# A change to a kernel

A Trainium2 kernel in raw Bass. Each change is traced through the code before it is run; then its result is given, and at the end why.

## The inputs

From the reference program:

~~~python
D_MODEL = 1024
BATCH = 1
SEQ = 512
DEPTH = 1
GLA_HEADS = 4
GLA_DK = 128
GLA_DV = 256
GLA_GATE_RANK = 16
GLA_GATE_NORM = 16.0
GLA_CHUNK = 64
SWA_HEADS = 16
SWA_KV_HEADS = 4
SWA_HEAD_DIM = 64
SWA_WINDOW = 128
SWA_BLOCK = 128
ROPE_THETA = 500000.0
ROPE_DIM = SWA_HEAD_DIM // 4
PEER_HEADS = 8
PEER_NKEYS = 128
PEER_EXPERTS = PEER_NKEYS * PEER_NKEYS
PEER_QDIM = 256
PEER_TOPK = 16
PEER_TOKEN_BLOCK = 128
NORM_EPS = 1e-6
GLA_KW = GLA_HEADS * GLA_DK
GLA_VW = GLA_HEADS * GLA_DV
SWA_QW = SWA_HEADS * SWA_HEAD_DIM
SWA_KVW = SWA_KV_HEADS * SWA_HEAD_DIM
IN_SPLITS = (GLA_KW, GLA_KW, GLA_VW, GLA_VW, GLA_GATE_RANK, SWA_QW, SWA_KVW, SWA_KVW, D_MODEL, D_MODEL)
IN_WIDTH = sum(IN_SPLITS)
IN_SPLIT_POINTS = tuple(int(v) for v in np.cumsum(IN_SPLITS)[:-1])
DEPTH_2 = 2
N_MIXERS = 2
GDN_K_HEADS = 8
GDN_V_HEADS = 16
GDN_HEAD_K = 128
GDN_HEAD_V = 128
GDN_CONV = 4
GDN_CHUNK = 64
GDN_QK = GDN_K_HEADS * GDN_HEAD_K
GDN_V = GDN_V_HEADS * GDN_HEAD_V
SC_CONV = 3
def setup_inputs(seed=0):
    out = dict(first_inputs(seed))
    for name, value in second_inputs(seed + 1).items():
        if name != "x":
            out[name + "_2"] = value
    return out
def setup_inputs(seed=0):
    import zlib
    import numpy as np
    out = dict(_drawn_inputs(seed))
    spreads = {}
    factors = {'gla_norm_g': 4.431,
     'q_norm_g': 8.0,
     'k_norm_g': 8.0,
     'attn_sinks': 8.0,
     'norm_ffn_g': 8.0}
    for name, (base, spread) in spreads.items():
        noise = np.random.default_rng([zlib.crc32(name.encode()), seed]).standard_normal(out[name].shape)
        drawn = base * np.exp(spread * noise) if base else spread * noise
        out[name] = __import__('jax').numpy.asarray(drawn.astype(out[name].dtype))
    for name, factor in factors.items():
        out[name] = (out[name] * factor).astype(out[name].dtype)
    return out
~~~

## The kernel

This version passes the check below. Parts that the changes do not touch are left out, as marked.

~~~python
from contextlib import ExitStack
import numpy as np
import concourse.bass as bass
from concourse import mybir
F32 = mybir.dt.float32
F32R = mybir.dt.float32r
U32 = mybir.dt.uint32
ALU = mybir.AluOpType
ACT = mybir.ActivationFunctionType
AX_X = mybir.AxisListType.X
P = 128
T = 512
NT = T // P
D = 1024
KD = D // P
EPS = 1e-6
C = 64
NCH = T // C
# ... lines 19 to 28 left out
GF_AT = 128
SWA_GATE = 7
SC_TILES = 16
TAIL = 4
TOP = 224 * 1024 - 128
NEG = -1e30
def mm3(pe, out, lhs, rhs, start, stop):
    (lh, ll), (rh, rl) = lhs, rhs
    pe.matmul(out, lh, rh, start=start, stop=False)
    pe.matmul(out, lh, rl, start=False, stop=False)
    return pe.matmul(out, ll, rh, start=False, stop=stop)
# ... lines 40 to 42 left out
def steps(eng, n, body):
    body(0)
    with eng.Fori(1, n - 1) as i:
        body(i)
    body(n - 1)
def flat(ap):
    return ap.rearrange("p a b -> p (a b)")
class Phase:
    def __init__(self, nc, tag):
        self.nc, self.tag, self.ctx, self.sems = nc, tag, ExitStack(), []
# ... lines 53 to 59 left out
    def sb(self, name, shape, dt=F32):
        return self.ctx.enter_context(self.nc.sbuf_tensor(f"{self.tag}_{name}", shape, dt))
    def psum(self, name="ps"):
        return self.ctx.enter_context(self.nc.psum_tensor(f"{self.tag}_{name}", [P, 8, 512], F32))
    def sem(self, name):
        self.sems.append(self.nc.alloc_semaphore(f"{self.tag}_{name}"))
        return self.sems[-1]
class Ahead:
    def __init__(self, nc, tag, below, shape, src):
        size = int(np.prod(shape[1:])) * 4
        at = TOP - below * 1024
        self.raw = nc.alloc_sbuf_tensor_at(f"{tag}_first_raw", shape, F32, offset=at + 2 * size)
        self.wh = nc.alloc_sbuf_tensor_at(f"{tag}_first_wh", shape, F32R, offset=at)
        self.wl = nc.alloc_sbuf_tensor_at(f"{tag}_first_wl", shape, F32R, offset=at + size)
        self.src = src
        self.raw_in, self.w_hi, self.w_lo = (nc.alloc_semaphore(f"{tag}_first_{n}") for n in ("raw_in", "w_hi", "w_lo"))
class GlaFirst:
    def __init__(self, nc, w_dram, glr_dram):
        self.raw = nc.alloc_sbuf_tensor_at("gla_raw", [P, KD, GLA_COLS], F32, offset=TOP - 24 * 1024)
        self.gh = nc.alloc_sbuf_tensor_at("gla_gh", [P, KD, P], F32R, offset=TOP - 81 * 1024)
        self.gl = nc.alloc_sbuf_tensor_at("gla_gl", [P, KD, P], F32R, offset=TOP - 77 * 1024)
        self.glr = nc.alloc_sbuf_tensor_at("gla_glr", [P, KD, GLA_R], F32, offset=TOP - 73 * 1024)
        self.w_dram, self.glr_dram = w_dram, glr_dram
        self.raw_in, self.glr_in, self.zeroed = (nc.alloc_semaphore(f"gla_first_{n}") for n in ("raw_in", "glr_in", "zeroed"))
class GateFirst:
    def __init__(self, nc, w_dram):
        shape = [P, KD, P]
        self.raw = [nc.alloc_sbuf_tensor_at(f"swa_raw{u}", shape, F32, offset=TOP - (12 - 4 * u) * 1024) for u in range(2)]
        self.wh = nc.alloc_sbuf_tensor_at("swa_wh0", shape, F32R, offset=TOP - 36 * 1024)
        self.wl = nc.alloc_sbuf_tensor_at("swa_wl0", shape, F32R, offset=TOP - 32 * 1024)
        self.src = [w_dram[f, 0][:, 0] for f in range(2)]
        self.w_in = [nc.alloc_semaphore(f"swa_first_w_in{u}") for u in range(2)]
        self.w_hi, self.w_lo, self.gate_mm = (nc.alloc_semaphore(f"swa_first_{n}") for n in ("w_hi", "w_lo", "gate_mm"))
class GfFirst:
    def __init__(self, nc, ba_dram, w_dram):
        self.ba = nc.alloc_sbuf_tensor_at("gf_ba", [P, KD, P], F32, offset=TOP - GF_AT - 8 * 1024)
        self.bah = nc.alloc_sbuf_tensor_at("gf_bah", [P, KD, P], F32R, offset=TOP - GF_AT - 24 * 1024)
        self.bal = nc.alloc_sbuf_tensor_at("gf_bal", [P, KD, P], F32R, offset=TOP - GF_AT - 4 * 1024)
        self.raw = nc.alloc_sbuf_tensor_at("gf_raw0", [P, KD, 2 * P], F32, offset=TOP - GF_AT - 32 * 1024)
        self.ba_dram, self.w_dram = ba_dram, w_dram
        self.ba_in, self.ba_hi, self.ba_lo, self.raw_in = (nc.alloc_semaphore(f"gf_first_{n}") for n in ("ba_in", "ba_hi", "ba_lo", "raw_in"))
class GdnFirst:
    def __init__(self, nc):
        shape = [P, 4, P]
# ... lines 104 to 110 stand in the diff
        gain = ph.sb("gain", [P, D])
        ss, ms, rt, rs = (ph.sb(n, [P, NT]) for n in ("ss", "ms", "rt", "rs"))
        ps = ph.psum()
# ... lines 114 to 120 left out
        with nc.Block() as block:
            @block.sync
            def _(sp):
                for n in range(0, NT, 2):
                    sp.dma_start(x[:, n, :], x_dram[rows(n), :]).then_inc(x_in[n], 16)
                sp.dma_start(ident[:], ident_dram).then_inc(ident_in, 16)
                sp.dma_start(first.glr[:], first.glr_dram).then_inc(first.glr_in, 16)
                sp.dma_start(first.raw[:], first.w_dram).then_inc(first.raw_in, 16)
# ... lines 129 to 173 left out
def gla(nc, hh, hl, oa, ident, drams, first, nxt):
    w_dram, glr_dram, gk2_dram, bgk_dram, gain_dram, tri_dram, reset_dram = drams
    with Phase(nc, "gla") as ph:
        weights = [P, KD, GLA_COLS]
        wh = nc.alloc_sbuf_tensor_at("gla_wh", weights, F32R, offset=TOP - 72 * 1024)
        wl = nc.alloc_sbuf_tensor_at("gla_wl", weights, F32R, offset=TOP - 48 * 1024)
        raw, raw_in, gh, gl, glr, glr_in = first.raw, first.raw_in, first.gh, first.gl, first.glr, first.glr_in
# ... lines 181 to 188 left out
        reset = ph.sb("reset", [P, T])
# ... lines 190 to 203 left out
        S = ph.sb("S", [P, NCH, GLA_DV])
# ... lines 205 to 211 left out
        ps = ph.psum()
        small_in, gain_in = ph.sem("small_in"), ph.sem("gain_in")
        zeroed = ph.sem("zeroed")
# ... lines 215 to 217 left out
        w_hi, w_lo = ph.sem("w_hi"), ph.sem("w_lo")
# ... lines 219 to 225 left out
        NS = NCH - 1
# ... lines 227 to 260 left out
                def split(h):
                    act.wait_ge(raw_in, 16 * (h + 1))
                    act.activation(wh[:, :, QK], raw[:, :, QK], ACT.Copy).then_inc(w_hi, 1)
                    act.activation(wh[:, :, VR], raw[:, :, VR], ACT.Copy).then_inc(w_hi, 1)
# ... lines 265 to 311 left out
                def split(h, part):
                    cols = (QK, VR)[part]
                    dve.wait_ge(w_hi, 2 * h + part + 1)
                    dve.tensor_tensor(wl[:, :, cols], raw[:, :, cols], wh[:, :, cols].bitcast(F32), ALU.subtract).then_inc(w_lo, 1)
# ... lines 316 to 457 left out
def swa_heads(nc, ps, hh, hl, qT, kT, v, ident, drams, first, gates):
    w_dram, qg_dram, kg_dram, cos_dram, sin_dram = drams
    NH = GRP + 1
    with Phase(nc, "sh") as ph:
        raw = first.raw
        wh = [first.wh, ph.sb("wh1", [P, KD, SWA_COLS], F32R)]
        wl = [first.wl, ph.sb("wl1", [P, KD, SWA_COLS], F32R)]
        raw_in, w_hi, w_lo = first.raw_in, first.w_hi, first.w_lo
# ... lines 466 to 500 left out
                def split(h):
                    act.wait_ge(raw_in, 16 * (h + 1))
                    if h >= 2:
                        act.wait_ge(proj, (h - 1) * NT)
                    act.activation(wh[h % 2][:], raw[:], ACT.Copy).then_inc(w_hi, 1)
# ... lines 506 to 594 left out
def swa_attend(nc, ps, hh, hl, qT, kT, v, ob, ga, ident, drams, first, nxt):
    mask_dram, sinks_dram, w_dram = drams
# ... lines 597 to 599 left out
    with Phase(nc, "swa") as ph:
# ... lines 601 to 605 left out
        raw = first.raw
        wh = [first.wh, ph.sb("wh1", [P, KD, P], F32R)]
        wl = [first.wl, ph.sb("wl1", [P, KD, P], F32R)]
        w_in, w_hi, w_lo, gate_mm = first.w_in, first.w_hi, first.w_lo, first.gate_mm
# ... lines 610 to 615 left out
        with nc.Block() as block:
# ... lines 617 to 735 left out
            def _(pe):
# ... lines 737 to 756 left out
                ahead = gates()
# ... lines 758 to 786 left out
        raw = [first.raw, ph.sb("raw1", [P, 2, KD, P])]
        wh = [first.wh, ph.sb("wh1", [P, 2, KD, P], F32R)]
        wl = [first.wl, ph.sb("wl1", [P, 2, KD, P], F32R)]
# ... lines 790 to 792 left out
        ps = ph.psum()
        raw_in, w_hi, w_lo = [first.raw_in, ph.sem("raw_in")], [first.w_hi, ph.sem("w_hi")], [first.w_lo, ph.sem("w_lo")]
# ... lines 795 to 810 left out
                def split(j, u):
                    act.wait_ge(raw_in[u], 16 * (j + 1))
                    after(act, gemm[u], (u + 1) * j)
                    act.activation(wh[u][:], raw[u][:], ACT.Copy).then_inc(w_hi[u], 1)
# ... lines 815 to 831 left out
                def split(j, u):
                    dve.wait_ge(w_hi[u], j + 1)
                    dve.tensor_tensor(wl[u][:], raw[u][:], wh[u][:].bitcast(F32), ALU.subtract).then_inc(w_lo[u], 1)
# ... lines 835 to 864 left out
class Arena:
    def __init__(self, nc, ph, nbytes, name, start=None):
        self.nc, self.tag = nc, ph.tag
        if start is None:
            ph.sb(name, [P, nbytes // 4])
            start = nc.sbuf_base - nbytes
        self.start, self.end = start, start + nbytes
        self.here = self.start
# ... lines 873 to 876 left out
    def sb(self, name, shape, dt=F32):
        at = self.here
        self.here += (int(np.prod(shape[1:])) * 4 + 31) // 32 * 32
        assert self.here <= self.end, name
        return self.nc.alloc_sbuf_tensor_at(f"{self.tag}_{name}", shape, dt, offset=at)
# ... lines 882 to 889 left out
def project(nc, tag, src, kt, w_dram, res_dram, x, store, first, ident, hh, hl, post_dram=None, pre_dram=None, nxt=None, start=None, ps=None, lead=()):
    RAW, RING, LAST = 3, 5, TAIL
# ... lines 892 to 895 left out
        raw = [first.raw] + [area.sb(f"raw{i}", [P, D]) for i in range(1, RAW)]
        wh = [first.wh] + [area.sb(f"wh{i}", [P, D], F32R) for i in range(1, RING)]
        wl = [first.wl] + [area.sb(f"wl{i}", [P, D], F32R) for i in range(1, RING)]
# ... lines 899 to 901 left out
        ps = ph.psum() if ps is None else ps
        w_hi, w_lo = first.w_hi, first.w_lo
        raw_in = [first.raw_in] + [ph.sem(f"raw_in{i}") for i in range(1, RAW)]
# ... lines 905 to 1035 left out
def peer(nc, hh, hl, x, ident, drams, g_dram, h_dram, load, store, first_q, nxt):
# ... lines 1037 to 1040 left out
    UB, RING, Q, GT, PER = 2, 3, 4, 64, 16
    ND, TD = PEER_DENSE, PEER_DENSE * P
    NS, GU, GV, EACH, AHEAD, DRAWN = PEER_H * PEER_K, 3, 8, 3, 2, 2
# ... lines 1044 to 1057 left out
    with Phase(nc, "pe") as ph:
        u_raw = [flat(x[:])[:, i * 2048:(i + 1) * 2048].rearrange("p (k c) -> p k c", k=KD) for i in range(2)]
        split = Arena(nc, ph, 48 * 1024, "split")
# ... lines 1061 to 1077 left out
        raw, wh, wl = first_q.raw, first_q.wh, first_q.wl
        raw_in, w_hi, w_lo = first_q.raw_in, first_q.w_hi, first_q.w_lo
# ... lines 1080 to 1103 left out
        first = [area.sb(f"first{u}", [P, Q, NKEYS]) for u in range(4)]
# ... lines 1105 to 1111 left out
        gate = [area.sb(f"gate{i}", [P, TD // GT, UB, GT]) for i in range(2)]
# ... lines 1113 to 1116 left out
        ps = ph.psum()
# ... lines 1118 to 1122 left out
        u_in, h_out, keys_in, g_out, h_in, g_in, v_in = (
# ... lines 1124 to 1151 left out
        with nc.Block() as block:
# ... lines 1153 to 1227 left out
            def _(act):
# ... lines 1229 to 1303 left out
                def body(j):
                    for r in range(BODY):
                        t, it = j * BODY + (A_END + r), j * BODY + r
                        split_u(t + AHEAD, t + AHEAD, 16 * ((t + AHEAD) // 2 + 1))
                        for e in range(UB):
                            gelu(t, t, e, 16 * (t // 2))
                            for q in range(2 * e, 2 * e + 2):
# ... lines 1311 to 1313 left out
                                at = (r % 4) * PER + q * Q
# ... lines 1315 to 1580 left out
            def _(pe):
# ... lines 1582 to 1670 left out
                for m in range(NT):
                    pe.wait_ge(normed, m + 1)
                    for k in range(KD):
                        last = pe.transpose(ps[:, BANKS[m] + k // 4, k % 4 * P:(k % 4 + 1) * P], xn[m % 2][:, k * P:(k + 1) * P], ident[:])
                    last.then_inc(back, 1)
# ... lines 1676 to 1682 stand in the diff
        weights, at0 = [P, KD, 2 * P], (TOP - GF_AT - 20 * 1024, TOP - GF_AT - 56 * 1024)
        wh = [nc.alloc_sbuf_tensor_at(f"gf_wh{u}", weights, F32R, offset=at0[u]) for u in range(2)]
        wl = [nc.alloc_sbuf_tensor_at(f"gf_wl{u}", weights, F32R, offset=at0[u] + 8 * 1024) for u in range(2)]
        raw = [first_w.raw, nc.alloc_sbuf_tensor_at("gf_raw1", weights, F32, offset=at0[1] + 16 * 1024)]
        bah, bal, ba_hi, ba_lo = first_w.bah, first_w.bal, first_w.ba_hi, first_w.ba_lo
# ... lines 1688 to 1701 left out
        sdrow = ph.sb("sdrow", [P, NCH])
        cols = ph.sb("cols", [P, 5, KH, NCH])
# ... lines 1704 to 1710 stand in the diff
        tmp = area[:, 2 * C * C:2 * C * C + 1024]
        DIAG = H * C + H
# ... lines 1713 to 1716 left out
        LO, HI = slice(32, 48), slice(0, 16)
        grow, yrow, erow, egrow, ekrow, dlrow, reset = (area[LO, i * T:(i + 1) * T] for i in range(7))
# ... lines 1719 to 1727 left out
        (small_in, logits, row_v, row_a, rows_out, r_in, turned, cols_ok, w_hi, w_lo, proj, tap0, tap,
         silu_ok, sq_ok, ss_mm, ssq_ok, kk_ok, ktr_ok, dif, dd_ok, e_ok, ke_ok, qe_ok, kd_ok, ssk_ok, vtr_ok, vb_ok, zeroed,
         ones_ok, at_in, bt_in, rt_in, rho_v, rho_a, rho_mm, rr_ok, scaled, elim, u_out, row_v2, conv_in, w_lo0, w_lov, turned_u, kept_u, cleared) = (
            ph.sem(n) for n in ("small_in logits row_v row_a rows_out r_in turned cols_ok w_hi w_lo proj tap0 "
# ... lines 1732 to 1739 stand in the diff
        def packed(h, field):
            return pk_dram[h][:, :, field].rearrange("i p f -> p i f")
# ... lines 1742 to 1744 left out
        def low_done(eng, n):
            if n < OWN:
                eng.wait_ge(w_lo, n)
            else:
                eng.wait_ge(w_lov, n - OWN + 1)
        def share(amounts, it):
# ... lines 1751 to 1756 left out
        with nc.Block() as block:
            @block.sync
            def _(sp):
# ... lines 1760 to 1775 left out
                for rw, a, to in [(rw, a, a) for rw in range(4) for a in range(2)] + [(3, 1, 0), (3, 0, 1)]:
                    slot = rw if to == a else 4
                    sp.dma_start(R[:, slot, :, to, :], rows_dram[rw, a].rearrange("h (i w) -> h i w", w=C)).then_inc(r_in, 16)
                for a in range(2):
                    sp.dma_start(flat(E[0][:])[a * C:(a + 1) * C, :], rows_dram[0, a, 0].partition_broadcast(C)).then_inc(g_in[0], 16)
                sp.dma_start(bt[:], rows_dram[1].rearrange("a h (i w) -> (a h i) w", w=C)).then_inc(bt_in, 16)
                def keep(h):
                    b = h % 2
                    sp.wait_ge(ke_ok, h + 1)
                    for a in range(2):
                        sp.dma_start(ad_dram[a, h].rearrange("i s t -> s i t"), ke[b][a * C:(a + 1) * C, :, :]).then_inc(ke_out[b], 16)
                    sp.wait_ge(qe_ok, h + 1)
                    sp.dma_start(packed(h, GDN_AT), qe[b][:]).then_inc(qe_out[b], 16)
                    sp.wait_ge(kd_ok, h + 1)
                    sp.dma_start(packed(h, GDN_KD), kd[b][:]).then_inc(kd_out[b], 16)
                def keep_v(m):
                    sp.wait_ge(vb_ok, m + 1)
                    sp.dma_start(packed(m, GDN_VB), vb[m % 2][:]).then_inc(vb_out[m % 2], 16)
                for it in range(NB):
# ... lines 1795 to 1800 stand in the diff
                        sp.wait_ge(silu_ok, 4 * it + 4)
                        sp.dma_start(packed(it, GDN_QK), kqp[it % 2][:].rearrange("p i f w -> p i (f w)")).then_inc(kqp_out[it % 2], 16)
                    if it + 1 < KH:
                        b = (it + 1) % 2
                        for a in range(2):
                            sp.dma_start(flat(E[b][:])[a * C:(a + 1) * C, :],
                                         rows_dram[0, a, it + 1].partition_broadcast(C)).then_inc(g_in[b], 16)
                    if it == KH:
                        for b in range(2):
                            sp.wait_ge(ke_out[b], 32 * (KH // 2))
                            sp.wait_ge(qe_out[b], 16 * (KH // 2))
                            sp.wait_ge(kd_out[b], 16 * (KH // 2))
                            sp.wait_ge(kqp_out[b], 16 * (KH // 2))
                        sp.dma_start(at, ad_dram.rearrange("a h i s t -> (a h i) s t")).then_inc(at_in, 16)
# ... lines 1815 to 1819 left out
                    if it == KH + 6:
                        sp.wait_ge(elim, 2 * (H - 1))
                        sp.dma_start(ud_dram.rearrange("a h i c t -> (a h i) (c t)"), utf).then_inc(u_out, 16)
                        sp.wait_ge(turned_u, 1)
# ... lines 1824 to 1831 stand in the diff
                    for a in range(2):
                        half = slice(a * C, (a + 1) * C)
# ... lines 1834 to 1841 stand in the diff
                for b in range(2):
                    pool.memset(qe[b][:], 0.0).then_inc(zeroed, 1)
# ... lines 1844 to 1846 left out
                def differ(h):
                    g = E[h % 2][:]
                    pool.wait_ge(g_in[h % 2], 32 * (h // 2) + 32)
# ... lines 1850 to 1856 left out
                pool.memset(utf, 0.0).then_inc(zeroed, 1)
                pool.wait_ge(zeroed, 3)
                pool.memset(utf[:, 0:C * C:C + 1], 1.0).then_inc(zeroed, 1)
                differ(0)
# ... lines 1861 to 1876 stand in the diff
                    act.wait_ge(w_in[n % 2], 16 * (n // 2) + 16)
# ... lines 1878 to 2072 left out
            def _(pe):
# ... lines 2074 to 2099 left out
                for it in range(NB):
                    ahead = project(it + 1) if it + 1 < NB else iter(())
# ... lines 2102 to 2117 left out
                    if it < KH:
# ... lines 2119 to 2137 left out
                        for i in range(NCH):
                            last = pe.transpose(cell(6, i), wide(kqp[b], i, 1), ident[:])
# ... lines 2140 to 2145 stand in the diff
                        if m == 1:
                            pe.wait_ge(kd_ok, KH)
                            pe.wait_ge(ssk_ok, KH)
                        if m >= 2:
                            pe.wait_ge(vb_ok, m - 1)
# ... lines 2151 to 2156 stand in the diff
    with Phase(nc, "gb") as ph:
        pk = [ph.sb(f"pk{u}", [P, GDN_AT.start]) for u in range(NR)]
        at = [[ph.sb(f"at{u}{l}", [P, B, P]) for l in range(2)] for u in range(2)]
# ... lines 2160 to 2169 stand in the diff
        og = [[ph.sb(f"og{u}{l}", [P, NCH, P]) for l in range(2)] for u in range(2)]
        gz = [[ph.sb(f"gz{u}{l}", [P, 2, T]) for l in range(2)] for u in range(2)]
        pt = ph.sb("pt", [P, 2, T])
        junk = ph.sb("junk", [P, B, P])
        gain = ph.sb("gain", [P, 1])
# ... lines 2175 to 2182 stand in the diff
        pk_in = [ph.sem(f"pk_in{u}") for u in range(NR)]
        at_in = [[ph.sem(f"at_in{u}{l}") for l in range(2)] for u in range(2)]
        ub_in = [first.ub_in] + [[ph.sem(f"ub_in{u}{l}") for l in range(2)] for u in range(1, 3)]
        x_ok, r_ok, t_ok, vn_ok, d_ok, s_ok, q_ok, sq_ok = (
            [ph.sem(f"{n}{l}") for l in range(2)] for n in "x_ok r_ok t_ok vn_ok d_ok s_ok q_ok sq_ok".split())
        NS, LAST = NCH - 1, STEPS * NCH
# ... lines 2189 to 2194 stand in the diff
            return pk[(2 * g + l) % NR]
        def head(l, g):
# ... lines 2197 to 2214 left out
        with nc.Block() as block:
            @block.sync
            def _(sp):
                def load(l, g):
                    q = 2 * g + l
                    if q >= NR:
                        pl, pg = (q - NR) % 2, (q - NR) // 2
                        if pg % NCH == NS:
                            sp.wait_ge(t_ok[pl], pg + 1)
                        else:
                            sp.wait_ge(d_ok[pl], nth(pg) + 1)
                    sp.dma_start(pk[q % NR][:], pk_dram[head(l, g), g % NCH][:, 0:GDN_AT.start]).then_inc(pk_in[q % NR], 16)
                def load_at(l, g):
                    u, i = (g // B) % 2, g % NCH
                    if g >= 2 * B:
                        sp.wait_ge(o_ok, burst(l, g - 2 * B) + 1)
                    sp.dma_start(at[u][l][:], pk_dram[head(l, g), i:i + B][:, :, GDN_AT].rearrange("i p f -> p i f")).then_inc(at_in[u][l], 16)
                def load_u(l, g):
# ... lines 2233 to 2235 left out
                    else:
                        sp.wait_ge(zeroed, 2 * u + l + 3)
                    for a in range(2):
                        sp.dma_start(ub[u][l][rows[a], :, a * C:(a + 1) * C],
                                     ud_dram[a, h, i:i + B].rearrange("i c t -> c i t")).then_inc(ub_in[u][l], 16)
                def load_rc(n):
                    l, i, h = n % 2, n // 2 * B % NCH, head(n % 2, n // 2 * B)
                    sp.wait_ge(m2_mm, n - 1)
                    for a in range(2):
                        sp.dma_start(rc[l][rows[a], :, a * C:(a + 1) * C],
                                     rc_dram[a, h, i:i + B].rearrange("i c t -> c i t")).then_inc(rc_in[l], 16)
                def load_z(f):
                    if f >= 2:
                        sp.wait_ge(z_lo, f - 1)
# ... lines 2250 to 2273 stand in the diff
                    if g % B == 1 and 2 * B <= g + 7 < LAST:
                        for l in range(2):
                            load_u(l, g + 7)
                    if g % B == 1 and 2 * B <= g + 3 < LAST:
                        for l in range(2):
                            load_at(l, g + 3)
                    if due(c, i) is not None and due(c, i) + 2 < NM:
                        load_rc(due(c, i) + 2)
                sp.wait_ge(z_lo, 2 * KH - 1)
                sp.dma_start(nxt.raw[:], nxt.src).then_inc(nxt.raw_in, 16)
            @block.gpsimd
            def _(pool):
                def finish(l, c):
                    h = 2 * c + l
                    pool.wait_ge(hi_ok, h + 1)
                    pool.tensor_tensor(ot[1][:, 2 * h:2 * h + 2, :], pt[:], ot[0][:, 2 * h:2 * h + 2, :].bitcast(F32),
                                       ALU.subtract).then_inc(lo_ok, 1)
                def split(f):
                    pool.wait_ge(z_in[f % 2], 16 * (f // 2) + 16)
                    if f >= 2:
                        pool.wait_ge(z_mm, f - 1)
# ... lines 2295 to 2309 stand in the diff
                pool.wait_ge(nxt.raw_in, 16)
# ... lines 2311 to 2315 left out
            def _(act):
# ... lines 2317 to 2343 left out
                def finish(l, c):
                    h = 2 * c + l
                    act.wait_ge(joined, 2 * h + 2)
                    act.activation(ot[0][:, 2 * h:2 * h + 2, :], pt[:], ACT.Copy).then_inc(hi_ok, 1)
                def gate(f):
# ... lines 2349 to 2367 stand in the diff
                        corner(due(c, i))
                    carried(0, g)
                    fresh(0, g)
                    carried(1, g)
# ... lines 2372 to 2379 stand in the diff
                        root(c - 1)
                    if c and i in (5, 7):
                        finish(i // 7, c - 1)
                square(1, LAST - 1)
                root(STEPS - 1)
                finish(0, STEPS - 1)
                for half in range(2):
                    cut = slice(half * T // 2, (half + 1) * T // 2)
                    act.wait_ge(joined, 2 * HEADS - 1 + half)
                    act.activation(ot[0][:, 2 * HEADS - 2:2 * HEADS, cut], pts[-1][:, :, cut], ACT.Copy).then_inc(hi_ok, 1)
            @block.vector
            def _(dve):
# ... lines 2392 to 2494 left out
                dve.tensor_tensor(ot[1][:, 2 * h:2 * h + 2, :], pt[:], ot[0][:, 2 * h:2 * h + 2, :].bitcast(F32), ALU.subtract).then_inc(lo_ok, 1)
# ... lines 2496 to 2502 left out
                for half in range(2):
                    cut = slice(half * T // 2, (half + 1) * T // 2)
                    dve.wait_ge(hi_ok, HEADS + half)
                    dve.tensor_tensor(ot[1][:, 2 * HEADS - 2:2 * HEADS, cut], pts[-1][:, :, cut],
                                      ot[0][:, 2 * HEADS - 2:2 * HEADS, cut].bitcast(F32), ALU.subtract).then_inc(lo_ok, 1)
# ... lines 2508 to 2518 stand in the diff
                            if k == KD - 1:
                                last.then_inc(z_mm, 1)
                            yield
                ahead = project()
                def corner(n, joins):
                    pe.wait_ge(rc_in[n % 2], 32 * (n // 2) + 32)
                    if n:
                        pe.wait_ge(merged, n)
# ... lines 2527 to 2530 left out
                    last.then_inc(m1_mm, 1)
                def merge(n):
                    pe.wait_ge(m1_ok, n + 1)
                    for j in range(B):
                        last = pe.matmul(ps[:, BT, j * P:(j + 1) * P], m1[:, j, :], rc[n % 2][:, j, :], start=True, stop=True)
                    last.then_inc(m2_mm, 1)
# ... lines 2537 to 2573 left out
                def turn(l, c, half):
                    pe.wait_ge(scaled, 2 * c + l + 1)
                    pe.wait_ge(merged, min(4 * (c + 1) + 5 + l, NM))
                    if turn_bank(l, c, half) in (BZ, BZ + 1):
                        pe.wait_ge(z_sb, 2 * KH)
                    elif turn_bank(l, c, half) == BO:
                        pe.wait_ge(og_ok, burst(1, LAST - 1) + 1)
                    elif 4 * c + 2 * l + half:
                        pe.wait_ge(joined, 4 * c + 2 * l + half)
                    for j in range(B):
                        last = pe.transpose(ps[:, turn_bank(l, c, half), j * P:(j + 1) * P], og[c % 2][l][:, half * B + j, :], ident[:])
# ... lines 2585 to 2592 stand in the diff
                    n = due(c, i)
                    if n is not None:
                        corner(n, 4 * max(c - 1, 0) + (2 if c and i == 5 else 0))
                    carry(0, g)
                    next(ahead, None)
# ... lines 2598 to 2606 left out
                        turn(1, c - 1, i - 6)
                    if g and g % B == 0:
# ... lines 2609 to 2619 stand in the diff
                    pe.wait_ge(q_ok[l], STEPS * NS)
                    pe.wait_ge(s_ok[l], STEPS * NS)
                lead_in(pe, ps, ot, nxt, GO_LEAD)
# ... lines 2623 to 2625 left out
def short_conv(nc, hh, hl, ot, drams, first, nxt):
    w_dram, conv_dram = drams
    N = SC_TILES
    with Phase(nc, "sc") as ph:
        raw = [first.raw, ph.sb("raw1", [P, KD, 2 * P])]
        wh = [first.wh, ph.sb("wh1", [P, KD, 2 * P], F32R)]
        wl = [first.wl, ph.sb("wl1", [P, KD, 2 * P], F32R)]
# ... lines 2633 to 2639 left out
        ps = ph.psum()
        conv_in, zeroed, cg_ok, cu_ok, tap, sz_ok, y_ok, yz_ok, hi_ok, lo_ok = (
            ph.sem(n) for n in ("conv_in", "zeroed", "cg_ok", "cu_ok", "tap", "sz_ok", "y_ok", "yz_ok", "hi_ok", "lo_ok"))
        raw_in, w_hi, w_lo = [first.raw_in, ph.sem("raw_in")], [first.w_hi, ph.sem("w_hi")], [first.w_lo, ph.sem("w_lo")]
        gemm = [ph.sem(f"gemm{i}") for i in range(2)]
        with nc.Block() as block:
# ... lines 2646 to 2661 left out
                def split(j, i):
                    act.wait_ge(raw_in[i], 16 * (j + 1))
                    after(act, gemm[i], 2 * j)
                    act.activation(wh[i][:], raw[i][:], ACT.Copy).then_inc(w_hi[i], 1)
# ... lines 2666 to 2684 left out
            def _(dve):
                def split(j, i):
                    dve.wait_ge(w_hi[i], j + 1)
                    dve.tensor_tensor(wl[i][:], raw[i][:], wh[i][:].bitcast(F32), ALU.subtract).then_inc(w_lo[i], 1)
                def step(j):
# ... lines 2690 to 2710 left out
                    dve.tensor_tensor(ot[1][:, j, :], yz[:], ot[0][:, j, :].bitcast(F32), ALU.subtract).then_inc(lo_ok, 1)
                dve.memset(cu[:, 0:2], 0.0).then_inc(zeroed, 1)
                dve.wait_ge(zeroed, 1)
# ... lines 2714 to 2717 left out
            def _(pe):
                def step(j):
                    for i in range(2):
# ... lines 2721 to 2723 left out
                        for half in range(2):
                            for k in range(KD):
                                cols = slice(half * P, (half + 1) * P)
                                last = mm3(pe, ps[:, 2 * i + half, :], (wh[i][:, k, cols], wl[i][:, k, cols]),
                                           (hh[:, k, :], hl[:, k, :]), k == 0, k == KD - 1)
                            last.then_inc(gemm[i], 1)
                steps(pe, N, step)
# ... lines 2731 to 2746 stand in the diff
                    a["post_gain0"], a["pre_gain1"], sc_first, None, ps, GO_LEAD)
        short_conv(nc, hh, hl, ot, (a["sc_w"], a["sc_conv"]), sc_first, so_first)
        project(nc, "so", ot, 2 * KD, a["sc_wo"], None, xo, out, so_first, ident, hh, hl, a["post_gain1"])
def program(nc, a, out):
    x1_dram = nc.dram_tensor("x1_scratch", (T, D), F32, kind="Internal").ap()
    x2_dram = nc.dram_tensor("x2_scratch", (T, D), F32, kind="Internal").ap()
    gdn_drams = [nc.dram_tensor(f"{n}_scratch", shape, F32, kind="Internal").ap()
# ... lines 2754 to 2758 left out
    with ExitStack() as top:
        def sb(name, shape, dt=F32, ctx=top):
            return ctx.enter_context(nc.sbuf_tensor(name, shape, dt))
        ident = sb("ident", [P, P])
        hh = sb("hh", [P, KD, T], F32R)
        hl = sb("hl", [P, KD, T], F32R)
# ... lines 2765 to 2791 left out
        gf_first = GfFirst(nc, a["gdn_ba"], a["gdn_w"][0, 0])
# ... lines 2793 to 2796 left out
OUT = ("out", (T, D))
# ... lines 2798 to 2803 left out
def laid_out(i):
# ... lines 2805 to 2817 left out
    a["reset"] = np.tile((ar(T) % C != 0).astype(np.float32), (P, 1))
# ... lines 2819 to 2866 left out
def kernel(**inputs):
# ... lines 2868 to 2873 left out
    name, shape = OUT
# ... lines 2875 to 2878 left out
~~~

## The check

Each version is built for the chip and then run in the instruction-level simulator with its race detector on. The run must end, and the outputs must be finite and agree with the reference within bounds. A version can fail by a data race, a semaphore race, a deadlock, NaN or inf, wrong values, a read of memory that it has not written, or a refusal by the build. The simulator fills memory that was never written with NaN and refuses most reads of bytes that still belong to an earlier tile.

## Change 1, to the kernel above

~~~diff
--- before.py
+++ after.py
@@ -104,7 +104,22 @@
         self.rc = [nc.alloc_sbuf_tensor_at(f"gb_rc{l}", shape, F32, offset=TOP - (20 - 2 * l) * 1024) for l in range(2)]
         self.ub = [nc.alloc_sbuf_tensor_at(f"gb_ub0{l}", shape, F32, offset=TOP - (16 - 2 * l) * 1024) for l in range(2)]
         self.zeroed = nc.alloc_semaphore("gb_first_zeroed")
+        self.vb_out = [nc.alloc_semaphore(f"gb_first_vb_out{u}") for u in range(2)]
         self.rc_in, self.ub_in = ([nc.alloc_semaphore(f"gb_first_{n}{l}") for l in range(2)] for n in ("rc_in", "ub_in"))
+class ZFirst:
+    def __init__(self, nc, w_dram):
+        shape = [P, KD, P]
+        at = [TOP - 12 * 1024, TOP - 32 * 1024]
+        self.wh = [nc.alloc_sbuf_tensor_at(f"z_wh{u}", shape, F32R, offset=at[u]) for u in range(2)]
+        self.wl = [nc.alloc_sbuf_tensor_at(f"z_wl{u}", shape, F32R, offset=at[u] + 4 * 1024) for u in range(2)]
+        self.raw = [nc.alloc_sbuf_tensor_at(f"z_raw{u}", shape, F32, offset=at[u] + 8 * 1024) for u in range(2)]
+        self.src = [w_dram[f // 2, 2][:, :, f % 2 * P:(f % 2 + 1) * P] for f in range(4)]
+        self.raw_in = [nc.alloc_semaphore(f"z_first_raw_in{u}") for u in range(2)]
+        self.w_hi, self.w_lo, self.z_mm = (nc.alloc_semaphore(f"z_first_{n}") for n in ("w_hi", "w_lo", "z_mm"))
+    def steps(self, pe, ps, f, hh, hl, first, count):
+        for k in range(first, first + count):
+            last = mm3(pe, ps[:, f, :], (self.wh[f][:, k, :], self.wl[f][:, k, :]), (hh[:, k, :], hl[:, k, :]), k == 0, k == KD - 1)
+        return last
 def norm_streamed(nc, x, x_dram, gain_dram, ident, ident_dram, hh, hl, first):
     with Phase(nc, "n1") as ph:
         xn = [ph.sb(f"xn{i}", [P, D]) for i in range(2)]
@@ -1676,7 +1691,7 @@
 GDN_F = 640
 GO_LEAD = (0, 1)
 GDN_QK, GDN_KD, GDN_VB, GDN_AT = (slice(a, b) for a, b in ((0, 256), (256, 384), (384, 512), (512, 640)))
-def gdn_front(nc, hh, hl, ident, gcols, rows_dram, sd_dram, ad_dram, ud_dram, rc_dram, pk_dram, drams, first_w, first, first_z):
+def gdn_front(nc, ps, hh, hl, ident, gcols, rows_dram, sd_dram, ad_dram, ud_dram, rc_dram, pk_dram, drams, first_w, first, first_z):
     w_dram, conv_dram, alog_dram, dt_dram, reset_dram, mask_dram = drams
     KH, NB, H = GDN_KH, 2 * GDN_KH, C // 2
     with Phase(nc, "gf") as ph:
@@ -1704,7 +1719,6 @@
         ssk, ssq, rk2, rq2, rk, bcol, tcol = (ph.sb(n, [P, KH, NCH]) for n in ("ssk", "ssq", "rk2", "rq2", "rk", "bcol", "tcol"))
         rr = ph.sb("rr", [P, P])
         rt, bt, br = (ph.sb(n, [P, C]) for n in ("rt", "bt", "br"))
-        ps = ph.psum()
         at = area[:, 0:C * C].rearrange("p (s t) -> p s t", s=C)
         utf = area[:, C * C:2 * C * C]
         ut = utf.rearrange("p (c i) -> p c i", c=C)
@@ -1732,8 +1746,9 @@
                                 "tap silu_ok sq_ok ss_mm ssq_ok kk_ok ktr_ok dif dd_ok e_ok ke_ok qe_ok kd_ok ssk_ok vtr_ok "
                                 "vb_ok zeroed ones_ok at_in bt_in rt_in rho_v rho_a rho_mm rr_ok scaled elim "
                                 "u_out row_v2 conv_in w_lo0 w_lov turned_u kept_u cleared").split())
-        w_in, g_in, kqp_out, ke_out, qe_out, kd_out, vb_out = (
-            [ph.sem(f"{n}{u}") for u in range(2)] for n in "w_in g_in kqp_out ke_out qe_out kd_out vb_out".split())
+        w_in, g_in, kqp_out, ke_out, qe_out, kd_out = (
+            [ph.sem(f"{n}{u}") for u in range(2)] for n in "w_in g_in kqp_out ke_out qe_out kd_out".split())
+        vb_out = first.vb_out
         w_in[0] = first_w.raw_in
         def source(n):
             return w_dram[n % KH, n // KH]
@@ -1795,6 +1810,12 @@
                     if it + 3 < NB:
                         low_done(sp, it + 1)
                         sp.dma_start(raw[(it + 3) % 2][:], source(it + 3)).then_inc(w_in[(it + 3) % 2], 16)
+                    if it in (2, 3):
+                        sp.dma_start(first_z.raw[it - 2][:], first_z.src[it - 2]).then_inc(first_z.raw_in[it - 2], 16)
+                    if it in (KH + 3, KH + 4):
+                        f = it - KH - 1
+                        sp.wait_ge(first_z.w_lo, f - 1)
+                        sp.dma_start(first_z.raw[f % 2][:], first_z.src[f]).then_inc(first_z.raw_in[f % 2], 16)
                     if 1 <= it <= KH:
                         keep(it - 1)
                     if it < KH:
@@ -1824,8 +1845,6 @@
                         sp.wait_ge(kept_u, 1)
                         sp.wait_ge(cleared, 1)
                         sp.dma_start(rc_dram.rearrange("a h i c t -> (a h i) (c t)"), flat(at)).then_inc(u_out, 16)
-                low_done(sp, NB - 2)
-                sp.dma_start(first_z.raw[:], first_z.src).then_inc(first_z.raw_in, 16)
                 sp.wait_ge(u_out, 32)
                 sp.wait_ge(first.zeroed, 4)
                 for l in range(2):
@@ -1834,8 +1853,6 @@
                         sp.dma_start(first.rc[l][half, :, half], rc_dram[a, l, 0:4].rearrange("i c t -> c i t")).then_inc(first.rc_in[l], 16)
                         sp.dma_start(first.ub[l][half, :, half], ud_dram[a, l, 0:4].rearrange("i c t -> c i t")).then_inc(first.ub_in[l], 16)
                 keep_v(KH - 1)
-                for b in range(2):
-                    sp.wait_ge(vb_out[b], 16 * (KH // 2))
             @block.gpsimd
             def _(pool):
                 pool.memset(one[:], 1.0).then_inc(ones_ok, 1)
@@ -1861,16 +1878,17 @@
                 for it in range(1, KH):
                     low(it + 2)
                     differ(it)
+                for f in range(2):
+                    pool.wait_ge(first_z.raw_in[f], 16)
+                    pool.tensor_copy(first_z.wh[f][:], first_z.raw[f][:]).then_inc(first_z.w_hi, 1)
+                    pool.wait_ge(first_z.w_hi, f + 1)
+                    pool.tensor_tensor(first_z.wl[f][:], first_z.raw[f][:], first_z.wh[f][:].bitcast(F32), ALU.subtract).then_inc(first_z.w_lo, 1)
                 pool.wait_ge(elim, 2 * (H - 1))
                 pool.memset(at[:, H:C, H:C], 0.0).then_inc(cleared, 1)
                 pool.wait_ge(proj, NB - 1)
                 for l in range(2):
                     pool.memset(first.ub[l][:], 0.0).then_inc(first.zeroed, 1)
                     pool.memset(first.rc[l][:], 0.0).then_inc(first.zeroed, 1)
-                pool.wait_ge(first_z.raw_in, 16)
-                pool.tensor_copy(first_z.wh[:], first_z.raw[:]).then_inc(first_z.w_hi, 1)
-                pool.wait_ge(first_z.w_hi, 1)
-                pool.tensor_tensor(first_z.wl[:], first_z.raw[:], first_z.wh[:].bitcast(F32), ALU.subtract).then_inc(first_z.w_lo, 1)
             @block.scalar
             def _(act):
                 def high(n):
@@ -2140,6 +2158,11 @@
                         last.then_inc(ktr_ok, 1)
                     else:
                         m = it - KH
+                        if m == KH - 1:
+                            pe.wait_ge(first_z.w_hi, 2)
+                            pe.wait_ge(first_z.w_lo, 2)
+                            pe.wait_ge(tap, 6 * (NB - 1))
+                            first_z.steps(pe, ps, 0, hh, hl, 0, KD).then_inc(first_z.z_mm, 1)
                         pe.wait_ge(silu_ok, 4 * KH + m + 1)
                         if m == 0:
                             pe.wait_ge(rr_ok, 1)
@@ -2151,6 +2174,7 @@
                         for i in range(NCH):
                             last = pe.transpose(cell(4 + 2 * (m % 2), i), wide(kqp[it % 2], i, 0), ident[:])
                         last.then_inc(vtr_ok, 1)
+                first_z.steps(pe, ps, 1, hh, hl, 0, KD // 2)
 def gdn_back(nc, ps, hh, hl, ot, ident, gcols, sd_dram, ud_dram, rc_dram, pk_dram, drams, first, first_z, nxt):
     w_dram, gain_dram = drams
     KH, NR, STEPS, B, H = GDN_KH, 6, GDN_KH // 2, 4, C // 2
@@ -2160,10 +2184,7 @@
         ub = [first.ub] + [[ph.sb(f"ub{u}{l}", [P, B, P]) for l in range(2)] for u in range(1, 3)]
         rc, rc_in, zeroed = first.rc, first.rc_in, first.zeroed
         m1 = ph.sb("m1", [P, B, P])
-        shape = [P, KD, P]
-        raw = [first_z.raw, ph.sb("raw1", shape)]
-        wh = [first_z.wh, ph.sb("wh1", shape, F32R)]
-        wl = [first_z.wl, ph.sb("wl1", shape, F32R)]
+        raw, wh, wl = first_z.raw, first_z.wh, first_z.wl
         S = [ph.sb(f"s{l}", [P, 2, P]) for l in range(2)]
         r = [ph.sb(f"r{l}", [P, P]) for l in range(2)]
         vn = [ph.sb(f"vn{l}", [P, B, P]) for l in range(2)]
@@ -2175,8 +2196,8 @@
         sd = ph.sb("sd", [P, 2, KH, NCH])
         ss = ph.sb("ss", [P, 2, 2, NCH])
         ms, rt, rs = (ph.sb(n, [P, 2, NCH]) for n in ("ms", "rt", "rs"))
-        z_hi, z_lo, z_in = first_z.w_hi, first_z.w_lo, [first_z.raw_in, ph.sem("z_in")]
-        z_mm, z_sb, m1_mm, m1_ok, m2_mm, merged = (ph.sem(n) for n in "z_mm z_sb m1_mm m1_ok m2_mm merged".split())
+        z_hi, z_lo, z_in, z_mm = first_z.w_hi, first_z.w_lo, first_z.raw_in, first_z.z_mm
+        z_sb, m1_mm, m1_ok, m2_mm, merged, m1_zero = (ph.sem(n) for n in "z_sb m1_mm m1_ok m2_mm merged m1_zero".split())
         (small_in, o_ok, og_ok, ms_ok, root_ok, rs_ok, scaled, turned, joined, hi_ok, lo_ok) = (
             ph.sem(n) for n in ("small_in o_ok og_ok ms_ok root_ok rs_ok scaled turned joined hi_ok "
                                 "lo_ok").split())
@@ -2189,6 +2210,8 @@
         full = [P, NCH, P]
         BO, BZ, BT = 4, 5, 7
         NM, HEADS = 4 * STEPS, 2 * STEPS
+        share = [3 + g % 2 for g in range(LAST)]
+        z_end = {f: next(g for g in range(LAST) if sum(share[:g + 1]) >= KD * (f - 1)) for f in range(2, 2 * KH)}
         pts = [pt] * (HEADS - 1) + [flat(raw[1][:]).rearrange("p (a t) -> p a t", a=2)]
         rows = (slice(0, C), slice(C, P))
         def slot(l, g):
@@ -2250,24 +2273,27 @@
                     sp.dma_start(raw[f % 2][:], w_dram[f // 2, 2][:, :, f % 2 * P:(f % 2 + 1) * P]).then_inc(z_in[f % 2], 16)
                 for l in range(2):
                     load(l, 0)
-                load_z(1)
                 sp.dma_start(sd[:].rearrange("p a h i -> p (a h i)"),
                              sd_dram.rearrange("v i -> (v i)").partition_broadcast(P)).then_inc(small_in, 16)
                 sp.dma_start(gain[:], gain_dram).then_inc(small_in, 16)
-                for g in (1, 2):
-                    for l in range(2):
-                        load(l, g)
                 for l in range(2):
-                    load_at(l, 0)
+                    load(l, 1)
                 for l in range(2):
                     load_u(l, B)
+                for l in range(2):
                     load_rc(2 + l)
+                    load_at(l, 0)
+                    load(l, 2)
+                for l in range(2):
                     load_at(l, B)
-                load_z(2)
                 for g in range(LAST):
                     c, i = g // NCH, g % NCH
-                    if i % 2 and g // 2 + 3 < 2 * KH:
-                        load_z(g // 2 + 3)
+                    for f in range(4, 2 * KH):
+                        if g == (z_end[f - 4] + 2 if f >= 6 else f - 4):
+                            load_z(f)
+                    if g + 3 == 6 * NCH // 2:
+                        for b in range(2):
+                            sp.wait_ge(first.vb_out[b], 16 * (KH // 2))
                     if g + 3 < LAST:
                         load(0, g + 3)
                         load(1, g + 3)
@@ -2295,15 +2321,20 @@
                     pool.tensor_copy(wh[f % 2][:], raw[f % 2][:]).then_inc(z_hi, 1)
                     pool.wait_ge(z_hi, f + 1)
                     pool.tensor_tensor(wl[f % 2][:], raw[f % 2][:], wh[f % 2][:].bitcast(F32), ALU.subtract).then_inc(z_lo, 1)
-                for u in range(1, 3):
-                    for l in range(2):
-                        pool.memset(ub[u][l][:], 0.0).then_inc(zeroed, 1)
-                pool.memset(m1[:], 0.0).then_inc(zeroed, 1)
-                split(1)
+                pool.memset(m1[:], 0.0).then_inc(m1_zero, 1)
+                for l in range(2):
+                    pool.memset(ub[1][l][:], 0.0).then_inc(zeroed, 1)
+                split(2)
+                for l in range(2):
+                    pool.memset(ub[2][l][:], 0.0).then_inc(zeroed, 1)
+                split(3)
+                for b in range(2):
+                    pool.wait_ge(first.vb_out[b], 16 * (KH // 2))
                 for g in range(LAST):
                     c, i = g // NCH, g % NCH
-                    if i % 2 and g // 2 + 2 < 2 * KH:
-                        split(g // 2 + 2)
+                    for f in range(4, 2 * KH):
+                        if g == z_end[f - 2] + 1:
+                            split(f)
                     if c and i in (5, 7) and g < LAST - 1:
                         finish(i // 7, c - 1)
                 pool.wait_ge(z_mm, 2 * KH - 1)
@@ -2349,19 +2380,21 @@
                     act.wait_ge(z_mm, f + 1)
                     if f >= 8:
                         act.wait_ge(joined, 2 * ((f - 8) // 2) + 2)
-                    act.activation(gz[(f // 4) % 2][f // 2 % 2][:, f % 2, :], ps[:, BZ + f % 2, :], ACT.Silu).then_inc(z_sb, 1)
+                    act.activation(gz[(f // 4) % 2][f // 2 % 2][:, f % 2, :], ps[:, f if f < 2 else BZ + f % 2, :], ACT.Silu).then_inc(z_sb, 1)
                 def corner(n):
                     act.wait_ge(m1_mm, n + 1)
                     if n:
                         act.wait_ge(m2_mm, n)
                     else:
-                        act.wait_ge(zeroed, 9)
+                        act.wait_ge(m1_zero, 1)
                     for a in range(2):
                         part, cut = slice(a * C + H, a * C + C), slice(a * C, a * C + H)
                         last = act.activation(m1[part, :, cut], by_block(ps[:, BT, :])[part, :, cut], ACT.Copy, scale=-1.0)
                     last.then_inc(m1_ok, 1)
                 corner(0)
+                gate(0)
                 corner(1)
+                gate(1)
                 for g in range(LAST):
                     c, i = g // NCH, g % NCH
                     if due(c, i) is not None:
@@ -2372,8 +2405,9 @@
                     fresh(1, g)
                     if g and g % B == 0:
                         square(1, g - 1)
-                    if i % 2:
-                        gate(g // 2)
+                    for f in range(2, 2 * KH):
+                        if g == min(z_end[f] + 1, LAST - 1):
+                            gate(f)
                     if g % B == B - 1:
                         square(0, g)
                     if c and i == 1:
@@ -2508,11 +2542,10 @@
             @block.tensor
             def _(pe):
                 def project():
-                    for f in range(2 * KH):
+                    for f in range(2, 2 * KH):
                         pe.wait_ge(z_hi, f + 1)
                         pe.wait_ge(z_lo, f + 1)
-                        if f >= 2:
-                            pe.wait_ge(z_sb, f - 1)
+                        pe.wait_ge(z_sb, f - 1)
                         for k in range(KD):
                             last = mm3(pe, ps[:, BZ + f % 2, :], (wh[f % 2][:, k, :], wl[f % 2][:, k, :]), (hh[:, k, :], hl[:, k, :]),
                                        k == 0, k == KD - 1)
@@ -2585,8 +2618,9 @@
                     last.then_inc(turned, 1)
                 for n in range(2):
                     corner(n, 0)
-                    next(ahead)
-                    next(ahead)
+                    last = first_z.steps(pe, ps, 1, hh, hl, KD // 2 + 2 * n, 2)
+                    if n:
+                        last.then_inc(z_mm, 1)
                     merge(n)
                 for g in range(LAST):
                     c, i = g // NCH, g % NCH
@@ -2609,11 +2643,14 @@
                         within(1, g - 1)
                     carry(1, g)
                     next(ahead, None)
+                    if g == 0:
+                        pe.wait_ge(z_sb, 2)
                     spread(0, g)
                     solve(1, g)
                     if g % B == B - 1:
                         within(0, g)
-                    next(ahead, None)
+                    if share[g] == 4:
+                        next(ahead, None)
                 spread(1, LAST - 1)
                 within(1, LAST - 1)
                 for l in range(2):
@@ -2731,16 +2768,16 @@
 def second_block(nc, sb, ident, hh, hl, a, x2_dram, gdn_drams, out, gf_first):
     rows_dram, sd_dram, ad_dram, ud_dram, rc_dram, pk_dram = gdn_drams
     gb_first = GdnFirst(nc)
-    z_first = Ahead(nc, "z", 12, [P, KD, P], a["gdn_w"][0, 2][:, :, 0:P])
+    z_first = ZFirst(nc, a["gdn_w"])
     go_first = Ahead(nc, "go", 12, [P, D], a["gdn_wo"][0])
     sc_first = Ahead(nc, "sc", 36, [P, KD, 2 * P], a["sc_w"][0, 0])
     so_first = Ahead(nc, "so", 12, [P, D], a["sc_wo"][0])
     with ExitStack() as o:
         gcols = sb("gcols", [P, 4, GDN_KH, NCH], F32, o)
-        gdn_front(nc, hh, hl, ident, gcols, rows_dram, sd_dram, ad_dram, ud_dram, rc_dram, pk_dram,
-                  [a[n] for n in ("gdn_w", "gdn_conv", "a_log", "dt_bias", "reset", "gdn_mask")], gf_first, gb_first, z_first)
-        ot = (sb("oth", [P, 2 * KD, T], F32R, o), sb("otl", [P, 2 * KD, T], F32R, o))
         with nc.psum_tensor("gb_go_ps", [P, 8, 512], F32) as ps:
+            gdn_front(nc, ps, hh, hl, ident, gcols, rows_dram, sd_dram, ad_dram, ud_dram, rc_dram, pk_dram,
+                      [a[n] for n in ("gdn_w", "gdn_conv", "a_log", "dt_bias", "reset", "gdn_mask")], gf_first, gb_first, z_first)
+            ot = (sb("oth", [P, 2 * KD, T], F32R, o), sb("otl", [P, 2 * KD, T], F32R, o))
             gdn_back(nc, ps, hh, hl, ot, ident, gcols, sd_dram, ud_dram, rc_dram, pk_dram, (a["gdn_w"], a["gdn_gain"]), gb_first, z_first, go_first)
             xo = sb("x3", [P, NT, D], F32, o)
             project(nc, "go", ot, 2 * KD, a["gdn_wo"], x2_dram, xo, None, go_first, ident, hh, hl,
~~~

### Trace

1. The hunks in order:
- `GdnFirst` gains `vb_out`. `ZFirst` places two z buffer sets at `TOP - 12 * 1024` and `TOP - 32 * 1024`, with two `raw_in` and `w_hi`, `w_lo`, `z_mm`.
- `gdn_front` takes `ps`; its own `ph.psum()` goes.
- Front SP: z raw loads at it 2, 3 and at KH+3, KH+4. The old late z load with `low_done(sp, NB - 2)` goes, and the closing `vb_out` wait goes.
- Front Pool: two z splits move ahead of `pool.wait_ge(elim, ...)` and `pool.wait_ge(proj, NB - 1)`.
- Front PE: `steps` for f=0 at m == KH-1 into bank 0, then half of f=1 into bank 1 after the loop.
- `gdn_back`: raw/wh/wl come from `first_z`; `z_mm` is shared and `m1_zero` is new. `share` and `z_end` set the pace, and loads, splits and gates are rescheduled.
- `second_block`: `ZFirst`, and one PSUM tensor over front and back.

2. Byte ranges of the new buffers. The shape [P, KD, P] is 8*128*4 = 4096 bytes per partition. Below TOP: z_wh0 is -12K to -8K, z_wl0 -8K to -4K, z_raw0 -4K to 0. Set 1: z_wh1 -32K to -28K, z_wl1 -28K to -24K, z_raw1 -24K to -20K. The rc and ub tiles take -20K to -12K (four tiles of 2048 bytes). Do z, rc and ub collide? They do not; the ranges abut.

3. Do the z buffers collide with the front's weights? `GF_AT = 128`. `at0[0]` is TOP-128-20K and weights [P, KD, 2P] are 8192 bytes. So gf_wh0 is (-20K-128) to (-12K-128), gf_wl0 is (-12K-128) to (-4K-128), and gf_raw0 is (-32K-128) to (-24K-128). bah is (-24K-128) to (-20K-128), bal is (-4K-128) to -128. Set 1 of gf lies from -56K-128 to -32K-128.
Overlaps: z_wh0 and most of z_wl0 lie on gf_wl0. z_wh1 and most of z_wl1 lie on gf_raw0. z_raw1 lies on bah, and its last 128 bytes on the first 128 bytes of gf_wh0. z_raw0 lies on bal only, so it is clear of gf_wl0, which ends at -4K-128.
Correctness therefore rests on the times of the writes.

4. z_raw0 at it=2. SP has passed `low_done(sp, it + 1)` with it+1 = 3. Are the PE reads of bal finished? SP has already issued loads from `rows_dram`, which derive from the logits; the exact waits are in left-out lines. Left open.

5. z_raw1 at it=3. SP has passed `low_done(sp, 4)`, then issues source(6) into raw[0], then z_raw1. Low tiles 0 to 3 are then done, which does not include tile 4. The front has NB = 2*KH weight tiles, alternating between two sets (`raw[(it + 3) % 2]`, `w_in[n % 2]`). Tile 4 uses wh[0]: ACT writes it and PE reads it for tile 4, then again for 6, 8 and on.
The DMA covers wh0's first 128 bytes (row k=0, columns 0 to 31). Does any wait tie this DMA to tile 4's write or to PE's reads? The printed line under `if it in (2, 3):` contains none, and nothing makes `high(6)` wait for `first_z.raw_in`. Pool reads z_raw1 only after its differ loop. A conflict exists here already.

6. Pool's z split. It follows `for it in range(1, KH): low(it + 2); differ(it)`, so with KH = 8 the last trip is low(9), differ(7). Its waits are `first_z.raw_in[f]` 16, which the SP fills at it 2 and 3, then its own `w_hi`. It then writes z_wh0 and z_wl0 over gf_wl0.
Who still uses gf_wl0? Even tiles 8, 10, 12, 14: PE reads wl[0] for them, and lows from OWN on are counted on `w_lov`, another engine's semaphore. Does Pool having done low(9) imply that PE finished tile 8? Tile 9 is in the other set, so a reuse guard there concerns tile 7. Tiles 10, 12 and 14 have not been projected. The PE loop projects one tile ahead, `project(it + 1)`, up to tile 15.
The old code put its z writes behind `pool.wait_ge(proj, NB - 1)`; the diff moves them above that wait and supplies no other. The engines run unordered except through semaphores, as the Trainium skill's architecture page says, so Pool writing and PE reading the same SBUF bytes is unordered.

7. Second set: z_wh1 and z_wl1 go over gf_raw0. SP keeps loading gf_raw0 through `source(it + 3)` for even numbers up to 14, guarded only by `low_done`, and ACT reads it. Pool's z write waits for none of these. It is a second conflict of the same kind. The contents would also be lost: a DMA for tile 12 or 14 can overwrite z_wh1 after Pool filled it.

8. Could PE's waits close it? `pe.wait_ge(first_z.w_hi, 2)`, `first_z.w_lo, 2` and `tap, 6 * (NB - 1)` protect the z matmul's inputs and bank 0 against earlier work. They come at m = KH-1, after the gf projections, and do not hold back Pool's writes. They leave the overlap untouched.

9. Counting the new schedule. KH = 8 gives STEPS = 4 and LAST = 32 for NCH = 8. `share` alternates 3, 4 and sums to 112 = 14*8, the k steps of f = 2 to 15. So z_end[15] = 31 and `next(...)` finds a g for every f. `z_mm` reaches 1 in the front, 2 after the second corner, and 16 at the end, so `z_mm, 2 * KH - 1` is reachable.

10. Possible deadlock in the front: SP at it = 11 waits `first_z.w_lo >= 1` and at 12 for 2. Pool's splits now precede its elim wait, so they depend only on loads issued at it 2 and 3 and on its differ loop. No cycle is visible. For f=2, z_raw0 is reloaded only after z_wl0's subtract finished, so that order holds.

11. `vb_out`: the back's SP and Pool both wait 16*(KH//2) = 64, with four keeps per parity. The SP wait is at g = 21, before load(0, 24) and load(1, 24), whose heads include the last stored one. `m1` has its own `m1_zero`, which ACT's first corner waits for at 1. `zeroed` increments remain 4 + 4, within `2 * u + l + 3` for u = 1, 2 (5, 6 then 7, 8 with first.zeroed's 4). Nothing else stops the build here.

12. Space in the back: stack tiles raw1, wh1, wl1 (12 KiB) go, and the fixed region's lower edge drops from -20K to -32K. The sum is unchanged.

13. Weighing: steps 5, 6 and 7 are unordered accesses to identical bytes. The earliest is the z_raw1 load at it = 3 against wh0; a larger one is Pool's z_wh0/z_wl0 over gf_wl0. Wrong values would follow, but the race detector should meet the unordered pair first. The forecast is a data race in SBUF during the front phase.

Verdict before the run: it fails with a data race (chance of passing: 4 in 100).

### Result

The version failed with a data race.

~~~text
RaceCondition: Single-core race (core 0)
READ(gf_wh0_14656) without proper synchronization with prior op WRITE(z_raw1_14646) that updates z_first_raw_in1 to 16, but this READ only waited on z_first_raw_in1 >= 0 since its last clear or decrement (40 increments before that are not counted). The prior op is SDMA packets on HWDGE queue of SP (qSPDynamicHW) engines 0,1,2,3,4,5,6,7,8,9,10,11,12,13,14,15 (#467 on engine 0).
Prior Instruction I-14728 :  SP DMACopy out=[dt.float32@z_raw1_14646_set:[[1024, 128], [128, 8], [1, 128]]] in=[dt.float32@in_gdn_w_set+524416:[[256, 1024], [1, 1], [1, 128]]] queue=qSPDynamicHW mode=Copy oob_is_err=True cce_op=AluOpType.bypass single_packet=False ant_dge_precooked=False  update:S[z_first_raw_in1]+=16
Current Instruction I-16165 :  PE Matmult wait:S[gf_ssq_ok]>=3 out=[dt.float32@gb_go_ps_set:[[4096, 128], [1, 512]]] in=[dt.float32r@hh_set:[[4096, 128], [1, 512]], dt.float32r@gf_wh0_14656_set:[[2048, 128], [1, 128]]] start_tensor_calc=True stop_tensor_calc=False tile_size=(128, 128) tile_position=(0, 0) 
~~~

## Trying a fix

Step 5 found it: `z_raw1`, loaded at `it = 3`, covers the first 128 bytes of `gf_wh0`, which PE reads in I-16165 having waited for `z_first_raw_in1 >= 0`. Steps 6 and 7 name the same slip in Pool's splits; all need `proj >= NB - 1`.

~~~diff
--- before.py
+++ after.py
@@ -1811,10 +1811,9 @@
                         low_done(sp, it + 1)
                         sp.dma_start(raw[(it + 3) % 2][:], source(it + 3)).then_inc(w_in[(it + 3) % 2], 16)
-                    if it in (2, 3):
-                        sp.dma_start(first_z.raw[it - 2][:], first_z.src[it - 2]).then_inc(first_z.raw_in[it - 2], 16)
-                    if it in (KH + 3, KH + 4):
-                        f = it - KH - 1
-                        sp.wait_ge(first_z.w_lo, f - 1)
-                        sp.dma_start(first_z.raw[f % 2][:], first_z.src[f]).then_inc(first_z.raw_in[f % 2], 16)
+                    if it == 2:
+                        sp.dma_start(first_z.raw[0][:], first_z.src[0]).then_inc(first_z.raw_in[0], 16)
+                    if it == KH + 6:
+                        sp.wait_ge(proj, NB - 1)
+                        sp.dma_start(first_z.raw[1][:], first_z.src[1]).then_inc(first_z.raw_in[1], 16)
                     if 1 <= it <= KH:
                         keep(it - 1)
@@ -1846,4 +1845,7 @@
                         sp.wait_ge(cleared, 1)
                         sp.dma_start(rc_dram.rearrange("a h i c t -> (a h i) (c t)"), flat(at)).then_inc(u_out, 16)
+                for f in (2, 3):
+                    sp.wait_ge(first_z.w_lo, f - 1)
+                    sp.dma_start(first_z.raw[f % 2][:], first_z.src[f]).then_inc(first_z.raw_in[f % 2], 16)
                 sp.wait_ge(u_out, 32)
                 sp.wait_ge(first.zeroed, 4)
@@ -1879,4 +1881,5 @@
                     low(it + 2)
                     differ(it)
+                pool.wait_ge(proj, NB - 1)
                 for f in range(2):
                     pool.wait_ge(first_z.raw_in[f], 16)
@@ -1886,5 +1889,4 @@
                 pool.wait_ge(elim, 2 * (H - 1))
                 pool.memset(at[:, H:C, H:C], 0.0).then_inc(cleared, 1)
-                pool.wait_ge(proj, NB - 1)
                 for l in range(2):
                     pool.memset(first.ub[l][:], 0.0).then_inc(first.zeroed, 1)
~~~

Both z sets lie only over weight set 0, `bah` and `bal`. Tile 14 is the last in that set, so `proj >= NB - 1` orders the late load and both splits. PE reaches that count before it waits for the splits, so no cycle is visible. The larger risk is hidden: the front no longer waits for `vb_out`, and the back's first stack writes may reach bytes that the last `vb` store still reads. Chance of passing: 60 in 100.

The patched version passed the check.

The run confirms the patched version as a whole; it was not run on a chip, and no hunk was tested alone. The patch cures the fault. It gives up the early load of `z_raw1`, the early splits and the reloads at `it = 11` and `12`. "All need `proj >= NB - 1`" is too strict for the second split's writes: over `gf_raw0` they need only tile 14's low part, though that split also waits for the late `z_raw1` load. "only over weight set 0, `bah` and `bal`" leaves out `gf_ba`, which shares bytes with `gf_wl0` and also lies under `z_wl0`. The run reported no `vb_out` conflict.

## Why change 1 failed

Deciding rule: engines order shared memory only through semaphores, which the Trainium skill's architecture page states. Before the change one z set lay at the top. Its load went over `bal` after `low_done(sp, NB - 2)`, and its split went over `gf_wl0` after `pool.wait_ge(proj, NB - 1)`.

On a chip. A chip would be exposed too: z data landing between ACT's write of `gf_wh0` and PE's read gives wrong weights. The damage to `gf_wh0` depends on timing and was not run.

The trace in hindsight. Step 5 decided it, and step 3 supplied the bytes.

Step 5 is false in "Low tiles 0 to 3 are then done, which does not include tile 4". At it = 3 SP reloads raw[0], which holds tile 4, with source(6), so `low_done(sp, 4)` must cover tile 4; the `w_lov` count `n - OWN + 1` also includes tile n. Tile 4's PE reads and tile 6 stay exposed to this load.

Step 4 was left open on left-out lines. Steps 6 and 7 name further overlaps that the message does not show, and no run tested them alone. The patched version leaves neither unordered: both splits stand behind `pool.wait_ge(proj, NB - 1)`.

To carry over. When a prefetch into fixed offsets moves earlier than the end of the phase that uses those bytes, compute both byte ranges including small constants such as `GF_AT`, and find the wait that ends each old use.
